# A change to a kernel

A Trainium2 kernel in Tile. Each change is traced through the code before it is run; then its result is given, and at the end why.

## The inputs

From the reference program:

~~~python
D_MODEL = 2048
BATCH = 1
SEQ = 256
DEPTH = 1
N_BRANCH = 3
NORM_EPS = 1e-6
POOL_WINDOWS = (2, 4, 8, 16)
POOL_GROUPS = 4
POOL_WIDTH = D_MODEL // 2
POOL_GROUP_DIM = POOL_WIDTH // POOL_GROUPS
SSM_INNER = D_MODEL
SSM_HEAD_DIM = 64
SSM_HEADS = SSM_INNER // SSM_HEAD_DIM
SSM_GROUPS = 4
SSM_HEADS_PER_GROUP = SSM_HEADS // SSM_GROUPS
SSM_STATE = 128
SSM_CONV = 4
SSM_CONV_DIM = SSM_INNER + 2 * SSM_GROUPS * SSM_STATE
SSM_CHUNK = 128
SC_WIDTH = D_MODEL // 2
SC_KERNEL = 3
IN_SPLITS = (POOL_WIDTH, POOL_WIDTH, SSM_INNER, SSM_CONV_DIM, SSM_HEADS, SC_WIDTH, SC_WIDTH, SC_WIDTH, SC_WIDTH, N_BRANCH * D_MODEL)
IN_PROJ_DIM = 2 * POOL_WIDTH + SSM_INNER + SSM_CONV_DIM + SSM_HEADS + 4 * SC_WIDTH + N_BRANCH * D_MODEL
kernel_name = 'hybrid_pool_ssd_shortconv_gated_merge'
_first_inputs = setup_inputs
_narrow_inputs = setup_inputs
~~~

The reference program's inputs, by name, type and shape:

~~~text
x: float32 [1, 256, 2048]
norm_w: float32 [1, 2048]
w_in: float32 [1, 2048, 17440]
b_gate: float32 [1, 6144]
pool_w: float32 [1, 4, 256, 256]
pool_scale: float32 [1, 1024]
ssm_conv_w: float32 [1, 4, 3072]
ssm_conv_b: float32 [1, 3072]
ssm_dt_bias: float32 [1, 32]
ssm_a_log: float32 [1, 32]
ssm_d: float32 [1, 32]
ssm_norm_w: float32 [1, 2048]
sc_conv_w: float32 [1, 3, 1024]
w_br_pool: float32 [1, 1024, 2048]
w_br_ssm: float32 [1, 2048, 2048]
w_br_conv: float32 [1, 1024, 2048]
w_out: float32 [1, 2048, 2048]
final_norm_w: float32 [2048]
~~~

## The kernel

This version passes the check below.

~~~python
from contextlib import ExitStack
import numpy as np
import concourse.bass as bass
import concourse.tile as tile
from concourse import mybir
from concourse._compat import with_exitstack
F32 = mybir.dt.float32
F32R = mybir.dt.float32r
AF = mybir.ActivationFunctionType
ALU = mybir.AluOpType
PSUM = bass.MemoryType.PSUM
P = 128
D = 2048
SEQ = 256
KT = D // P
WIN = (2, 4, 8, 16)
EPS = 1e-6
O_PU, O_PG, O_Z, O_XBC, O_DT = 0, 1024, 2048, 4096, 7168
O_CB, O_CC, O_CV, O_CG, O_GATE = 7200, 8224, 9248, 10272, 11296
IN_CHUNKS = (
    [("z", 0, [(O_DT, 32), (O_Z, 384)])]
    + [("z", i, [(O_Z + 384 + 416 * (i - 1), 416)]) for i in range(1, 5)]
    + [("xbc", j, [(O_XBC + 256 * j, 256)]) for j in (8, 9, 10, 11, 0, 1, 2, 3, 4, 5, 6, 7)]
    + [(s, j, [(o + 256 * j, 256)]) for s, o in (("pu", O_PU), ("pg", O_PG)) for j in range(4)]
    + [("gate", n, [(O_GATE + 512 * n, 512)]) for n in range(4)]
    + [(s, j, [(o + 256 * j, 256)]) for j in range(4) for s, o in (("cv", O_CV), ("cc", O_CC), ("cg", O_CG), ("cb", O_CB))]
    + [("gate", 4 * b + n, [(O_GATE + 2048 * b + 512 * n, 512)]) for b in (2, 1) for n in range(4)]
)
FIRST = (1, 1, 2, 2, 2, 2, 2, 2, 2)
OUT_CHUNKS = (512, 512, 512, 256, 256)
def pieces(n, kt):
    per = 1024 // n
    return (per,) * (kt // per)
def in_layout():
    where, off = {}, 0
    for c, (s, j, cols) in enumerate(IN_CHUNKS):
        n, k0, ps = sum(w for _, w in cols), 0, []
        for kts in FIRST if c == 0 else pieces(n, KT):
            ps.append((off, k0, kts))
            off += P * kts * n
            k0 += kts
        where[s, j] = (n, ps)
    return where, off
def chunk_layout(k, widths):
    res, off = [], 0
    for n in widths:
        k0, ps = 0, []
        for kts in pieces(n, k):
            ps.append((off, k0, kts))
            off += P * kts * n
            k0 += kts
        res.append((n, ps))
    return res
S_PS, S_CW, S_CB, S_SC = 0, 8, 104, 128
S_DTB, S_AL, S_D, S_INV, S_END = 152, 184, 216, 248, 312
C_ID, C_U, C_V, C_ONE, C_END = 0, 128, 256, 384, 512
@with_exitstack
def body(ctx, tc, x, xT, w_in, w_bp, w_bs, w_bc, w_o, pool_w, rows, smalls, consts, out):
    nc = tc.nc
    V, A, T, G = nc.vector, nc.scalar, nc.tensor, nc.gpsimd
    dma = nc.sync.dma_start
    one = ctx.enter_context(tc.tile_pool(name="one", bufs=1))
    wp = ctx.enter_context(tc.tile_pool(name="wp", bufs=3))
    g4 = ctx.enter_context(tc.tile_pool(name="g4", bufs=16))
    s2 = ctx.enter_context(tc.tile_pool(name="s2", bufs=2))
    pmm = ctx.enter_context(tc.tile_pool(name="pmm", bufs=4, space=PSUM))
    ptp = ctx.enter_context(tc.tile_pool(name="ptp", bufs=2, space=PSUM))
    pss = ctx.enter_context(tc.tile_pool(name="pss", bufs=2, space=PSUM))
    drm = ctx.enter_context(tc.tile_pool(name="drm", bufs=1, space=bass.MemoryType.DRAM))
    def g4t(name, shape=(P, 2, 512), dt=F32):
        return g4.tile(list(shape), dt, name=name, tag="g4")
    def s2t(name, bufs=2, dt=F32):
        return s2.tile([P, 512], dt, name=name, tag=name, bufs=bufs)
    def s1t(name, bufs=2):
        return s2.tile([P, SEQ], F32, name=name, tag=name, bufs=bufs)
    warm = s2t("sg")
    G.memset(warm, 0.0)
    wps = pss.tile([P, 512], F32, name="warm", tag="ss")
    for n in (512, 512, 256):
        T.matmul(wps[:, :n], warm[:, :P], warm[:, :n], start=True, stop=True)
    def load_split(src, off, kts, n, keep=False):
        raw = wp.tile([P, 1024], F32, name="raw", tag="raw", bufs=4)
        m = kts * n
        dma(out=raw[:, :m], in_=src[off:off + P * m].rearrange("(p m) -> p m", p=P))
        pool, th, tl = (g4, "g4", "g4") if keep else (wp, "wh", "wl")
        wh = pool.tile([P, 1024], F32R, name="wh", tag=th)
        wl = pool.tile([P, 1024], F32R, name="wl", tag=tl)
        with tc.high_priority(4000):
            A.activation(wh[:, :m], raw[:, :m], AF.Copy)
            V.tensor_tensor(out=wl[:, :m], in0=raw[:, :m], in1=wh[:, :m].bitcast(F32), op=ALU.subtract)
        return [w[:, :m].rearrange("p (k n) -> p k n", k=kts) for w in (wh, wl)]
    def pmm2():
        return [pmm.tile([P, 512], F32, name="acc", tag="acc") for _ in range(2)]
    def mm3(acc, hi, lo, wh, wl, n, first, last):
        T.matmul(acc[:, :n], hi, wh, start=first, stop=False)
        T.matmul(acc[:, :n], hi, wl, start=False, stop=False)
        T.matmul(acc[:, :n], lo, wh, start=False, stop=last)
    def tokens(src, n, ps, parts, kt, before=None):
        acc = pmm2()
        for off, k0, kts in ps:
            if before is not None:
                before(k0, kts)
            wh, wl = load_split(src, off, kts, n)
            for j in range(kts):
                hi, lo = parts(k0 + j)
                for t in range(2):
                    ts = slice(t * P, (t + 1) * P)
                    mm3(acc[t], hi[:, ts], lo[:, ts], wh[:, j], wl[:, j], n, k0 + j == 0, k0 + j == kt - 1)
        return acc
    def mmw(acc, wh, wl, hl, first, last):
        a, h = acc.rearrange("p (i s) -> p i s", i=2), hl.rearrange("p i s -> p (i s)")
        if not last:
            T.matmul(acc, wh, h, start=first, stop=False)
        T.matmul(a[:, 1], wl, hl[:, 0], start=False, stop=False)
        if last:
            T.matmul(acc, wh, h, start=False, stop=True)
    def channels(src, ps, hl, kt, acc):
        for off, k0, kts in ps:
            wh, wl = load_split(src, off, kts, SEQ)
            for j in range(kts):
                for b in range(2):
                    bs = slice(b * P, (b + 1) * P)
                    mmw(acc[b], wh[:, j, bs], wl[:, j, bs], hl[:, k0 + j], k0 + j == 0, k0 + j == kt - 1)
        return acc
    def whole(dst, acc):
        half = s1t("half", 2)
        A.copy(half, acc[:, SEQ:])
        V.tensor_tensor(out=dst, in0=acc[:, :SEQ], in1=half, op=ALU.add)
    where, _ = in_layout()
    xw = one.tile([P, KT + KT * SEQ], F32, name="xw", tag="yA")
    hl = one.tile([P, KT, 2, SEQ], F32R, name="hl", tag="hl")
    sqs = one.tile([P, SEQ], F32, name="sqs")
    def xk(k):
        return xw[:, KT + k * SEQ:KT + (k + 1) * SEQ]
    def load_h(k0, kts):
        a, b = KT + k0 * SEQ if k0 else 0, KT + (k0 + kts) * SEQ
        dma(out=xw[:, a:b], in_=xT[:, a:b])
        for k in range(k0, k0 + kts):
            A.activation(hl[:, k, 0], xk(k), AF.Copy, scale=xw[:, k:k + 1])
            V.scalar_tensor_tensor(out=hl[:, k, 1], in0=xk(k), scalar=xw[:, k:k + 1], in1=hl[:, k, 0].bitcast(F32), op0=ALU.mult, op1=ALU.subtract)
            if k == 0:
                A.activation(sqs, xk(k), AF.Square)
            else:
                sq = s1t("cin")
                A.activation(sq, xk(k), AF.Square)
                G.tensor_tensor(out=sqs, in0=sqs, in1=sq, op=ALU.add)
    def hparts(k):
        return hl[:, k, 0], hl[:, k, 1]
    def in_tokens(s, j, before=None):
        n, ps = where[s, j]
        return tokens(w_in, n, ps, hparts, KT, before)
    def in_channels(s, j):
        return channels(w_in, where[s, j][1], hl, KT, pmm2())
    zacc = [in_tokens("z", 0, load_h)]
    sm = one.tile([P, S_END], F32, name="sm")
    dma(out=sm, in_=smalls)
    cst = one.tile([P, C_END], F32, name="cst")
    dma(out=cst, in_=consts)
    ident, U, Vm, ones = (cst[:, c:c + P] for c in (C_ID, C_U, C_V, C_ONE))
    identr = one.tile([P, P], F32R, name="identr")
    V.tensor_copy(identr, ident)
    mhalf = one.tile([P, 1], F32, name="mhalf")
    G.memset(mhalf, -0.5)
    def rsqrt_mean(dst, ssum, n):
        V.tensor_scalar(dst, ssum, 1.0 / n, EPS, op0=ALU.mult, op1=ALU.add)
        G.tensor_tensor(out=dst, in0=dst, in1=mhalf.broadcast_to(list(dst.shape)), op=ALU.pow)
    rstd = one.tile([P, 2], F32, name="rstd")
    rrow = one.tile([P, SEQ], F32, name="rrow")
    ssq = pss.tile([P, 512], F32, name="ssq", tag="ss")
    for t in range(2):
        T.matmul(ssq[:, SEQ + t:SEQ + t + 1], sqs[:, t * P:(t + 1) * P], ones[:, :1], start=True, stop=True)
    rsqrt_mean(rstd, ssq[:, SEQ:SEQ + 2], D)
    for t in range(2):
        diag = s1t("sgc")
        V.tensor_scalar(diag[:, :P], ident, rstd[:, t:t + 1], None, op0=ALU.mult)
        T.matmul(ssq[:, t * P:(t + 1) * P], ones, diag[:, :P], start=True, stop=True)
    V.tensor_copy(rrow, ssq[:, :SEQ])
    zacc.append(in_tokens("z", 1))
    for k in range(KT):
        hk = s1t("ac")
        V.scalar_tensor_tensor(out=hk, in0=xk(k), scalar=xw[:, k:k + 1], in1=rrow, op0=ALU.mult, op1=ALU.mult)
        A.activation(hl[:, k, 0], hk, AF.Copy)
        V.tensor_tensor(out=hl[:, k, 1], in0=hk, in1=hl[:, k, 0].bitcast(F32), op=ALU.subtract)
    sz = [g4t(f"sz{g}") for g in range(4)]
    dtr = one.tile([P, 2, 32], F32, name="dtr")
    done = 0
    for i in range(5):
        acc = zacc[i] if i < 2 else in_tokens("z", i)
        skip, n = (32, 416) if i == 0 else (0, 416)
        for t in range(2):
            r = rstd[:, t:t + 1] if i < 2 else 1.0
            if i == 0:
                V.scalar_tensor_tensor(out=dtr[:, t], in0=acc[t][:, :32], scalar=r, in1=sm[:, S_DTB:S_DTB + 32], op0=ALU.mult, op1=ALU.add)
            sg = s2t("sg")
            A.activation(sg[:, :n - skip], acc[t][:, skip:n], AF.Sigmoid, scale=r)
            lo = done
            while lo < done + n - skip:
                hi = min(done + n - skip, (lo // 512 + 1) * 512)
                V.scalar_tensor_tensor(out=sz[lo // 512][:, t, lo % 512:lo % 512 + hi - lo], in0=acc[t][:, skip + lo - done:skip + hi - done], scalar=r, in1=sg[:, lo - done:hi - done], op0=ALU.mult, op1=ALU.mult)
                lo = hi
        done += n - skip
    e, u, q, dt, la = (one.tile([P, 2, 32], F32, name=f"dt_{k}") for k in ("e", "u", "q", "dt", "la"))
    V.scalar_tensor_tensor(out=e, in0=dtr, scalar=-1.0, in1=dtr, op0=ALU.mult, op1=ALU.min)
    A.activation(e, e, AF.Exp)
    ea = one.tile([P, 32], F32, name="ea")
    A.activation(ea, sm[:, S_AL:S_AL + 32], AF.Exp)
    V.tensor_scalar(u, e, 2.0, None, op0=ALU.add)
    V.reciprocal(u, u)
    V.tensor_tensor(out=e, in0=e, in1=u, op=ALU.mult)
    V.tensor_tensor(out=u, in0=e, in1=e, op=ALU.mult)
    V.tensor_scalar(q, u, 1.0 / 17.0, None, op0=ALU.mult)
    for m in (15, 13, 11, 9, 7, 5, 3):
        V.scalar_tensor_tensor(out=q, in0=q, scalar=1.0 / m, in1=u, op0=ALU.add, op1=ALU.mult)
    V.scalar_tensor_tensor(out=q, in0=q, scalar=1.0, in1=e, op0=ALU.add, op1=ALU.mult)
    V.tensor_scalar(u, dtr, 0.0, None, op0=ALU.max)
    V.scalar_tensor_tensor(out=dt, in0=q, scalar=2.0, in1=u, op0=ALU.mult, op1=ALU.add)
    for t in range(2):
        V.scalar_tensor_tensor(out=la[:, t], in0=dt[:, t], scalar=-1.0, in1=ea, op0=ALU.mult, op1=ALU.mult)
    cps = pss.tile([P, 2, P], F32, name="cps", tag="ss")
    for t in range(2):
        T.matmul(cps[:32, t], la[:, t], U, start=True, stop=True)
    cumT = one.tile([32, 2, P], F32, name="cumT")
    V.tensor_copy(cumT, cps[:32])
    cumd = drm.tile([2, 32, P], F32, name="cumd")
    dma(out=cumd.rearrange("t h l -> h t l"), in_=cumT)
    dps = pss.tile([P, 4, 32], F32, name="dps", tag="ss")
    for t in range(2):
        T.transpose(out=dps[:, t], in_=cumT[:, t], identity=ident[:32, :32])
    T.matmul(dps[:, 2], Vm, la[:, 0], start=True, stop=True)
    T.matmul(dps[:, 3], U, la[:, 1], start=True, stop=True)
    cum = one.tile([P, 2, 32], F32, name="cum")
    V.tensor_copy(cum, dps[:, :2])
    dec = one.tile([P, 2, 32], F32, name="dec")
    A.activation(dec, dps[:, 2:], AF.Exp)
    def conv(acc, xin, taps, bias):
        if bias is None:
            A.activation(acc, xin, AF.Copy, scale=taps[-1])
        else:
            A.activation(acc, xin, AF.Identity, scale=taps[-1], bias=bias)
        for back in range(1, len(taps)):
            V.scalar_tensor_tensor(out=acc[:, back:], in0=xin[:, :SEQ - back], scalar=taps[-1 - back], in1=acc[:, back:], op0=ALU.mult, op1=ALU.add)
    xs = [g4t(f"xs{g}") for g in range(4)]
    BT = g4t("BT", (P, 4, SEQ))
    CT = g4t("CT", (P, 4, SEQ))
    def xbc(j):
        acc = in_channels("xbc", j)
        tp = None if j >= 8 else ptp.tile([P, 2, 2, P], F32, name="tpx", tag="tp")
        for b in range(2):
            blk = 2 * j + b
            cin, ac, sg = s1t("cin"), s1t("ac"), s1t("sgc")
            whole(cin, acc[b])
            conv(ac, cin, [sm[:, S_CW + 4 * blk + i:S_CW + 4 * blk + i + 1] for i in range(4)], sm[:, S_CB + blk:S_CB + blk + 1])
            A.activation(sg, ac, AF.Sigmoid)
            o = s1t("xc") if j < 8 else (BT if j < 10 else CT)[:, blk % 4]
            V.tensor_tensor(out=o, in0=ac, in1=sg, op=ALU.mult)
            if j < 8:
                for t in range(2):
                    T.transpose(out=tp[:, t, b], in_=o[:, t * P:(t + 1) * P], identity=ident)
        if j < 8:
            c0 = 256 * (j % 2)
            A.copy(xs[j // 2][:, :, c0:c0 + 256], tp.rearrange("p t b c -> p t (b c)"))
    for j in (8, 9, 10, 11, 0, 1, 2, 3, 4, 5, 6, 7):
        xbc(j)
    def split_T(src, hiT, loT, t, nb=4):
        n = nb * P
        sh, sl = s2t("sh", 1, F32R), s2t("sl", 1, F32R)
        A.activation(sh[:, :n], src, AF.Copy)
        V.tensor_tensor(out=sl[:, :n], in0=src, in1=sh[:, :n].bitcast(F32), op=ALU.subtract)
        for part, dst, cp in ((sh, hiT, A.copy), (sl, loT, V.tensor_copy)):
            tp = ptp.tile([P, 512], F32, name="tp", tag="tp")
            for b in range(nb):
                T.transpose(out=tp[:, b * P:(b + 1) * P].bitcast(F32R), in_=part[:, b * P:(b + 1) * P], identity=identr)
            cp(dst[:, :, t * P:(t + 1) * P], tp[:, :n].rearrange("p (b s) -> p b s", b=nb))
    def heads(ap, t, h0, nh, w):
        return ap[:, t, h0:h0 + nh].unsqueeze(2).broadcast_to([P, nh, w])
    def by_head(ap):
        return ap.rearrange("p (h d) -> p h d", h=8)
    yTs = [None] * 4
    carry = {}
    def ssd(g, t):
        h0 = 8 * g
        if t == 0:
            cb = pss.tile([P, 512], F32, name="cb", tag="ss")
            T.matmul(cb[:, :SEQ], BT[:, g, :P], CT[:, g, :], start=True, stop=True)
            T.matmul(cb[:, SEQ:SEQ + P], BT[:, g, P:], CT[:, g, P:], start=True, stop=True)
            mcb = s2.tile([P, 3, P], F32, name="mcb", tag="mcb", bufs=1)
            V.tensor_tensor(out=mcb[:, 0], in0=cb[:, :P], in1=U, op=ALU.mult)
            V.tensor_tensor(out=mcb[:, 1], in0=cb[:, SEQ:SEQ + P], in1=U, op=ALU.mult)
            V.tensor_copy(mcb[:, 2], cb[:, P:SEQ])
            yTs[g] = (g4t("yh", (P, 4, SEQ), F32R), g4t("yl", (P, 4, SEQ), F32R))
            nw = s2t("nw", bufs=2)
            dma(out=nw, in_=rows[0:1, 512 * g:512 * (g + 1)].broadcast_to([P, 512]))
            xde = s2t("xde", 1)
            carry[g] = mcb, nw, xde
        mcb, nw, xde = carry[g]
        gm = s2.tile([P, 8, P], F32, name="gm", tag="gm", bufs=2)
        dma(out=gm, in_=cumd[t:t + 1, h0:h0 + 8].broadcast_to([P, 8, P]))
        for h in range(8):
            V.tensor_scalar(gm[:, h], gm[:, h], cum[:, t, h0 + h:h0 + h + 1], 0.0, op0=ALU.subtract, op1=ALU.min)
        A.activation(gm, gm, AF.Exp)
        V.tensor_tensor(out=gm, in0=gm, in1=mcb[:, t].unsqueeze(1).broadcast_to([P, 8, P]), op=ALU.mult)
        xg = by_head(xs[g][:, t])
        xd = s2t("xd", 1)
        V.tensor_tensor(out=by_head(xd), in0=xg, in1=heads(dt, t, h0, 8, 64), op=ALU.mult)
        yp = pss.tile([P, 512], F32, name="yp", tag="ss")
        for h in range(8):
            T.matmul(yp[:, 64 * h:64 * h + 64], gm[:, h], xd[:, 64 * h:64 * h + 64], start=True, stop=True)
        y = s2t("y", 1)
        V.tensor_tensor(out=by_head(y), in0=xg, in1=sm[:, S_D + h0:S_D + h0 + 8].unsqueeze(2).broadcast_to([P, 8, 64]), op=ALU.mult)
        V.tensor_tensor(out=y, in0=yp, in1=y, op=ALU.add)
        if t == 0:
            V.tensor_tensor(out=by_head(xde), in0=by_head(xd), in1=heads(dec, 0, h0, 8, 64), op=ALU.mult)
        else:
            yo = pss.tile([P, 512], F32, name="yo", tag="ss")
            T.matmul(yo, mcb[:, 2], xde, start=True, stop=True)
            yf = s2t("yf", bufs=1)
            V.tensor_tensor(out=by_head(yf), in0=by_head(yo), in1=heads(dec, 1, h0, 8, 64), op=ALU.mult)
            V.tensor_tensor(out=y, in0=y, in1=yf, op=ALU.add)
        V.tensor_tensor(out=y, in0=y, in1=sz[g][:, t], op=ALU.mult)
        sy = s2.tile([P, 1], F32, name="sy", tag="sy", bufs=4)
        jk = s2t("yf", bufs=1)
        A.activation(jk, y, AF.Square, accum_out=sy)
        rsqrt_mean(sy, sy, 512)
        V.scalar_tensor_tensor(out=y, in0=y, scalar=sy, in1=nw, op0=ALU.mult, op1=ALU.mult)
        split_T(y, *yTs[g], t)
    todo = [(g, t) for g in range(4) for t in range(2)]
    def some_ssd(n):
        for _ in range(n):
            if todo:
                ssd(*todo.pop(0))
    PAD = max(WIN)
    win = [one.tile([P, 2, PAD + SEQ], F32, name=f"win{i}") for i in range(3)]
    for w in win:
        G.memset(w[:, :, :PAD], 0.0)
    dhl = []
    for g, w in enumerate(WIN):
        acc = in_channels("pu", g)
        u0 = win[0]
        for b in range(2):
            whole(u0[:, b, PAD:], acc[b])
        s, back, i = u0, 1, 1
        while back < w:
            nxt = win[i]
            V.tensor_tensor(out=nxt[:, :, PAD:], in0=s[:, :, PAD:], in1=s[:, :, PAD - back:PAD + SEQ - back], op=ALU.add)
            s, back, i = nxt, 2 * back, 3 - i
        inv = sm[:, S_INV + 16 * g:S_INV + 16 * g + w].unsqueeze(1).broadcast_to([P, 2, w])
        dd = win[i][:, :, PAD:]
        V.tensor_tensor(out=dd[:, :, :w], in0=s[:, :, PAD:PAD + w], in1=inv, op=ALU.mult)
        V.tensor_tensor(out=dd[:, :, :w], in0=dd[:, :, :w], in1=u0[:, :, PAD:PAD + w], op=ALU.subtract)
        V.scalar_tensor_tensor(out=dd[:, :, w:], in0=s[:, :, PAD + w:], scalar=1.0 / w, in1=u0[:, :, PAD + w:], op0=ALU.mult, op1=ALU.subtract)
        dh = g4t("dhl", (P, 2, 2, SEQ), F32R)
        A.activation(dh[:, :, 0], dd, AF.Copy)
        V.tensor_tensor(out=dh[:, :, 1], in0=dd, in1=dh[:, :, 0].bitcast(F32), op=ALU.subtract)
        dhl.append(dh)
        some_ssd(1)
    def to_parts(yhl, k, y):
        A.activation(yhl[:, 0, k], y, AF.Copy)
        V.tensor_tensor(out=yhl[:, 1, k], in0=y, in1=yhl[:, 0, k].bitcast(F32), op=ALU.subtract)
    yp8 = one.tile([P, 2, 8, SEQ], F32R, name="yp8", tag="yA")
    for g in range(4):
        acc = in_channels("pg", g)
        yq = channels(pool_w, [(g * P * 512, 0, 2)], dhl[g], 2, [pss.tile([P, 512], F32, name="yq", tag="ss") for _ in range(2)])
        for b in range(2):
            k = 2 * g + b
            pg, sg, yv = s1t("cin"), s1t("sgc"), s1t("ac")
            whole(pg, acc[b])
            A.activation(sg, pg, AF.Sigmoid)
            V.tensor_tensor(out=pg, in0=pg, in1=sg, op=ALU.mult)
            whole(yv, yq[b])
            V.scalar_tensor_tensor(out=yv, in0=yv, scalar=sm[:, S_PS + k:S_PS + k + 1], in1=pg, op0=ALU.mult, op1=ALU.mult)
            to_parts(yp8, k, yv)
        some_ssd(1)
    mg = [None] * 4
    def gate(b, n, dst):
        acc = in_tokens("gate", 4 * b + n)
        br = s2t("nw", bufs=2)
        dma(out=br, in_=rows[2:3, 2048 * b + 512 * n:2048 * b + 512 * (n + 1)].broadcast_to([P, 512]))
        for t in range(2):
            V.tensor_tensor(out=dst[:, t], in0=acc[t], in1=br, op=ALU.add)
            A.activation(dst[:, t], dst[:, t], AF.Sigmoid)
    def project(src, n, kt, parts):
        w, ps = chunk_layout(kt, (512,) * 4)[n]
        return tokens(src, w, ps, parts, kt)
    for n in range(4):
        mg[n] = g4t(f"mg{n}")
        gate(0, n, mg[n])
        acc = project(w_bp, n, 8, lambda k: (yp8[:, 0, k], yp8[:, 1, k]))
        for t in range(2):
            V.tensor_tensor(out=mg[n][:, t], in0=acc[t], in1=mg[n][:, t], op=ALU.mult)
        some_ssd(1)
    some_ssd(8)
    yc8 = one.tile([P, 2, 8, SEQ], F32R, name="yc8", tag="yA")
    for j in range(4):
        vs = [s1t("cin"), s1t("cin")]
        for b, acc in enumerate(in_channels("cv", j)):
            whole(vs[b], acc)
        cs = [s1t("xc"), s1t("xc")]
        for b, acc in enumerate(in_channels("cc", j)):
            cp = s1t("sgc")
            whole(cp, acc)
            V.tensor_tensor(out=vs[b], in0=vs[b], in1=cp, op=ALU.mult)
            k = 2 * j + b
            conv(cs[b], vs[b], [sm[:, S_SC + 3 * k + i:S_SC + 3 * k + i + 1] for i in range(3)], None)
        for b, acc in enumerate(in_channels("cg", j)):
            gp, sg = s1t("ac"), s1t("sgc")
            whole(gp, acc)
            A.activation(sg, gp, AF.Sigmoid)
            V.tensor_tensor(out=gp, in0=gp, in1=sg, op=ALU.mult)
            V.tensor_tensor(out=cs[b], in0=cs[b], in1=gp, op=ALU.mult)
        for b, acc in enumerate(in_channels("cb", j)):
            bp = s1t("ac")
            whole(bp, acc)
            V.tensor_tensor(out=cs[b], in0=cs[b], in1=bp, op=ALU.mult)
            to_parts(yc8, 2 * j + b, cs[b])
    for n in range(4):
        sg = g4t("sg2")
        gate(2, n, sg)
        acc = project(w_bc, n, 8, lambda k: (yc8[:, 0, k], yc8[:, 1, k]))
        for t in range(2):
            V.tensor_tensor(out=sg[:, t], in0=acc[t], in1=sg[:, t], op=ALU.mult)
            V.tensor_tensor(out=mg[n][:, t], in0=mg[n][:, t], in1=sg[:, t], op=ALU.add)
    sgs = []
    for n in range(4):
        sgs.append(g4t(f"sgs{n}"))
        gate(1, n, sgs[n])
    mT = one.tile([P, 2, KT, SEQ], F32R, name="mT", tag="hl")
    for n in range(4):
        acc = project(w_bs, n, 16, lambda k: (yTs[k // 4][0][:, k % 4], yTs[k // 4][1][:, k % 4]))
        for t in range(2):
            V.tensor_tensor(out=sgs[n][:, t], in0=acc[t], in1=sgs[n][:, t], op=ALU.mult)
            V.tensor_tensor(out=mg[n][:, t], in0=mg[n][:, t], in1=sgs[n][:, t], op=ALU.add)
            split_T(mg[n][:, t], mT[:, 0, 4 * n:4 * n + 4], mT[:, 1, 4 * n:4 * n + 4], t)
    nch = len(OUT_CHUNKS)
    sso = one.tile([P, 2, nch], F32, name="sso")
    ss2 = one.tile([P, 2], F32, name="ss2")
    xo = [g4t(f"xo{i}", (P, 1024)) for i in range(4)]
    def xo_at(t, c0, n):
        return xo[2 * t + c0 // 1024][:, c0 % 1024:c0 % 1024 + n]
    def residual(acc, t, i, c0, n, xt, fr):
        o = xo_at(t, c0, n)
        V.tensor_tensor(out=o, in0=acc[:, :n], in1=xt[:, t, :n], op=ALU.add)
        jk = s2t("sg")
        A.activation(jk[:, :n], o, AF.Square, accum_out=sso[:, t, i:i + 1])
        if fr is not None:
            V.tensor_tensor(out=o, in0=o, in1=fr[:, :n], op=ALU.mult)
    def finish(t, fr, c_last):
        V.reduce_sum(out=ss2[:, t:t + 1], in_=sso[:, t, :], axis=mybir.AxisListType.X)
        rsqrt_mean(ss2[:, t:t + 1], ss2[:, t:t + 1], D)
        r = ss2[:, t:t + 1]
        for c0, n, eng in ((0, 512, 0), (512, 512, 1), (1024, 512, 0), (1536, c_last - 1536, 1)):
            o = xo_at(t, c0, n)
            if eng == 0:
                V.tensor_scalar(o, o, r, None, op0=ALU.mult)
            else:
                A.activation(o, o, AF.Copy, scale=r)
            if c0 < 1536:
                dma(out=out[t * P:(t + 1) * P, c0:c0 + n], in_=o)
        o = xo_at(t, c_last, D - c_last)
        V.scalar_tensor_tensor(out=o, in0=o, scalar=r, in1=fr[:, :D - c_last], op0=ALU.mult, op1=ALU.mult)
        dma(out=out[t * P:(t + 1) * P, 1536:], in_=xo_at(t, 1536, 512))
    c0 = 0
    for i, (n, ps) in enumerate(chunk_layout(KT, OUT_CHUNKS)):
        fr = s2t("nw", bufs=2)
        dma(out=fr[:, :n], in_=rows[3:4, c0:c0 + n].broadcast_to([P, n]))
        xt = g4t("xt")
        dma(out=xt[:, :, :n], in_=x.rearrange("(t p) d -> p t d", t=2)[:, :, c0:c0 + n])
        if i < nch - 1:
            acc = tokens(w_o, n, ps, lambda k: (mT[:, 0, k], mT[:, 1, k]), KT)
            for t in range(2):
                residual(acc[t], t, i, c0, n, xt, fr)
        else:
            acc = pmm2()
            ws = [load_split(w_o, off, kts, n, True) for off, _, kts in ps]
            for t in range(2):
                ts = slice(t * P, (t + 1) * P)
                for (wh, wl), (_, k0, kts) in zip(ws, ps):
                    for j in range(kts):
                        k = k0 + j
                        mm3(acc[t], mT[:, 0, k, ts], mT[:, 1, k, ts], wh[:, j], wl[:, j], n, k == 0, k == KT - 1)
                residual(acc[t], t, i, c0, n, xt, None)
                finish(t, fr, c0)
        c0 += n
def kernel(x, norm_w, w_in, b_gate, pool_w, pool_scale, ssm_conv_w, ssm_conv_b, ssm_dt_bias, ssm_a_log, ssm_d, ssm_norm_w, sc_conv_w, w_br_pool, w_br_ssm, w_br_conv, w_out, final_norm_w):
    import concourse.bacc as bacc
    from concourse.bass_utils import run_bass_kernel_spmd
    def chunks(w, widths):
        kt = w.shape[0] // P
        res, c0 = np.empty(w.size, np.float32), 0
        for n, ps in chunk_layout(kt, widths):
            for off, k0, kts in ps:
                res[off:off + P * kts * n] = w[k0 * P:(k0 + kts) * P, c0:c0 + n].reshape(kts, P, n).transpose(1, 0, 2).reshape(-1)
            c0 += n
        return res
    a = {k: np.asarray(v) for k, v in dict(x=x, norm_w=norm_w, w_in=w_in, b_gate=b_gate, pool_w=pool_w, pool_scale=pool_scale, ssm_conv_w=ssm_conv_w, ssm_conv_b=ssm_conv_b, ssm_dt_bias=ssm_dt_bias, ssm_a_log=ssm_a_log, ssm_d=ssm_d, ssm_norm_w=ssm_norm_w, sc_conv_w=sc_conv_w, w_br_pool=w_br_pool, w_br_ssm=w_br_ssm, w_br_conv=w_br_conv, w_out=w_out, final_norm_w=final_norm_w).items()}
    x2 = np.ascontiguousarray(a["x"][0])
    wi = a["w_in"][0]
    where, total = in_layout()
    flat = np.empty(total, np.float32)
    for s, j, cols in IN_CHUNKS:
        n, ps = where[s, j]
        w = np.concatenate([wi[:, c:c + m] for c, m in cols], axis=1).reshape(KT, P, n)
        for off, k0, kts in ps:
            flat[off:off + P * kts * n] = w[k0:k0 + kts].transpose(1, 0, 2).reshape(-1)
    def lanes(v, n):
        return v.reshape(n, P).T
    def same(v):
        return np.broadcast_to(v.reshape(1, -1), (P, v.size))
    inv = np.float32(1.0) / np.minimum(np.arange(1, 17)[None, :], np.array(WIN)[:, None]).astype(np.float32)
    smalls = np.concatenate(
        [
            lanes(a["pool_scale"][0], 8),
            a["ssm_conv_w"][0].reshape(4, 24, P).transpose(2, 1, 0).reshape(P, 96),
            lanes(a["ssm_conv_b"][0], 24),
            a["sc_conv_w"][0].reshape(3, 8, P).transpose(2, 1, 0).reshape(P, 24),
            same(a["ssm_dt_bias"][0]),
            same(a["ssm_a_log"][0]),
            same(a["ssm_d"][0]),
            same(inv),
        ],
        axis=1,
    )
    rows = np.zeros((4, 6144), np.float32)
    rows[0, :2048] = a["ssm_norm_w"][0]
    rows[1, :1024] = a["pool_scale"][0]
    rows[2] = a["b_gate"][0]
    rows[3, :2048] = a["final_norm_w"]
    k, l = np.arange(P)[:, None], np.arange(P)[None, :]
    consts = np.concatenate([np.eye(P), k <= l, k > l, np.ones((P, P))], axis=1).astype(np.float32)
    arrays = {
        "x_tok": x2,
        "x_chn": np.concatenate([lanes(a["norm_w"][0], KT), x2.T.reshape(KT, P, SEQ).transpose(1, 0, 2).reshape(P, KT * SEQ)], axis=1),
        "w_in_c": flat,
        "w_bp_c": chunks(a["w_br_pool"][0], (512,) * 4),
        "w_bs_c": chunks(a["w_br_ssm"][0], (512,) * 4),
        "w_bc_c": chunks(a["w_br_conv"][0], (512,) * 4),
        "w_o_c": chunks(a["w_out"][0], OUT_CHUNKS),
        "pool_w_c": np.ascontiguousarray(a["pool_w"][0].reshape(4, 2, P, 256).transpose(0, 2, 1, 3)).reshape(-1),
        "rows": rows,
        "smalls": np.ascontiguousarray(smalls),
        "consts": np.ascontiguousarray(consts),
    }
    nc = bacc.Bacc("TRN2", target_bir_lowering=False, num_devices=1)
    args = [nc.dram_tensor(n, v.shape, F32, kind="ExternalInput").ap() for n, v in arrays.items()]
    args.append(nc.dram_tensor("out", (SEQ, D), F32, kind="ExternalOutput").ap())
    with tile.TileContext(nc) as tc:
        body(tc, *args)
    r = run_bass_kernel_spmd(nc, [arrays], core_ids=[0])
    return r.results[0]["out"].reshape(1, SEQ, D)
~~~

## The check

Each version is built for the chip and then run in the instruction-level simulator with its race detector on. The run must end, and the outputs must be finite and agree with the reference within bounds. A version can fail by a data race, a semaphore race, a deadlock, NaN or inf, wrong values, a read of memory that it has not written, or a refusal by the build. The simulator fills memory that was never written with NaN and refuses most reads of bytes that still belong to an earlier tile. Tile gives a tile its slot at its first write; tiles of one tag take their slots in the order in which the code first writes them, while other ready work may be reordered; a deadlock over slots is found when the kernel is built. The race detector takes semaphore waits and drains, with what follows from them, as order. Queue order serves between TensorE's matmuls and transposes, except in the row-tile case below; on another engine it does not order a compute instruction's write after an earlier compute instruction's read, whatever the distance. It also counts as data races, when nothing orders them, two engines on one PSUM bank and 32-partition quadrant, reads included; two matmuls from different row tiles of one tiling mode into one bank and quadrant; and two Pool instructions in which different Q7 cores both read or both write the same 16 partitions, the cores being counted from each operand's start partition. A wait on an engine's compute instruction covers its earlier compute instructions. Most reads of SBUF or PSUM bytes last written under another tensor's name are refused, padding included.

## Change 1, to the kernel above

~~~diff
--- before.py
+++ after.py
@@ -157,8 +157,6 @@
     cst = one.tile([P, C_END], F32, name="cst")
     dma(out=cst, in_=consts)
     ident, U, Vm, ones = (cst[:, c:c + P] for c in (C_ID, C_U, C_V, C_ONE))
-    identr = one.tile([P, P], F32R, name="identr")
-    V.tensor_copy(identr, ident)
     mhalf = one.tile([P, 1], F32, name="mhalf")
     G.memset(mhalf, -0.5)
     def rsqrt_mean(dst, ssum, n):
@@ -242,35 +240,37 @@
     xs = [g4t(f"xs{g}") for g in range(4)]
     BT = g4t("BT", (P, 4, SEQ))
     CT = g4t("CT", (P, 4, SEQ))
-    def xbc(j):
+    def xbc(j, late):
         acc = in_channels("xbc", j)
-        tp = None if j >= 8 else ptp.tile([P, 2, 2, P], F32, name="tpx", tag="tp")
+        late()
+        outs = []
         for b in range(2):
             blk = 2 * j + b
             cin, ac, sg = s1t("cin"), s1t("ac"), s1t("sgc")
             whole(cin, acc[b])
             conv(ac, cin, [sm[:, S_CW + 4 * blk + i:S_CW + 4 * blk + i + 1] for i in range(4)], sm[:, S_CB + blk:S_CB + blk + 1])
             A.activation(sg, ac, AF.Sigmoid)
-            o = s1t("xc") if j < 8 else (BT if j < 10 else CT)[:, blk % 4]
+            o = s1t("xc", 3) if j < 8 else (BT if j < 10 else CT)[:, blk % 4]
             V.tensor_tensor(out=o, in0=ac, in1=sg, op=ALU.mult)
-            if j < 8:
+            outs.append(o)
+        def to_tokens():
+            tp = ptp.tile([P, 2, 2, P], F32, name="tpx", tag="tp")
+            for b in range(2):
                 for t in range(2):
-                    T.transpose(out=tp[:, t, b], in_=o[:, t * P:(t + 1) * P], identity=ident)
-        if j < 8:
+                    T.transpose(out=tp[:, t, b], in_=outs[b][:, t * P:(t + 1) * P], identity=ident)
             c0 = 256 * (j % 2)
             A.copy(xs[j // 2][:, :, c0:c0 + 256], tp.rearrange("p t b c -> p t (b c)"))
+        return to_tokens if j < 8 else lambda: None
+    late = lambda: None
     for j in (8, 9, 10, 11, 0, 1, 2, 3, 4, 5, 6, 7):
-        xbc(j)
-    def split_T(src, hiT, loT, t, nb=4):
-        n = nb * P
-        sh, sl = s2t("sh", 1, F32R), s2t("sl", 1, F32R)
-        A.activation(sh[:, :n], src, AF.Copy)
-        V.tensor_tensor(out=sl[:, :n], in0=src, in1=sh[:, :n].bitcast(F32), op=ALU.subtract)
-        for part, dst, cp in ((sh, hiT, A.copy), (sl, loT, V.tensor_copy)):
-            tp = ptp.tile([P, 512], F32, name="tp", tag="tp")
-            for b in range(nb):
-                T.transpose(out=tp[:, b * P:(b + 1) * P].bitcast(F32R), in_=part[:, b * P:(b + 1) * P], identity=identr)
-            cp(dst[:, :, t * P:(t + 1) * P], tp[:, :n].rearrange("p (b s) -> p b s", b=nb))
+        late = xbc(j, late)
+    def split_T(src, hiT, loT, t):
+        tp = ptp.tile([P, 4, P], F32, name="tp", tag="tp")
+        for b in range(4):
+            T.transpose(out=tp[:, b], in_=src[:, b * P:(b + 1) * P], identity=ident)
+        hi, lo = (d[:, :, t * P:(t + 1) * P] for d in (hiT, loT))
+        A.activation(hi, tp, AF.Copy)
+        V.tensor_tensor(out=lo, in0=tp, in1=hi.bitcast(F32), op=ALU.subtract)
     def heads(ap, t, h0, nh, w):
         return ap[:, t, h0:h0 + nh].unsqueeze(2).broadcast_to([P, nh, w])
     def by_head(ap):
@@ -300,13 +300,14 @@
         A.activation(gm, gm, AF.Exp)
         V.tensor_tensor(out=gm, in0=gm, in1=mcb[:, t].unsqueeze(1).broadcast_to([P, 8, P]), op=ALU.mult)
         xg = by_head(xs[g][:, t])
-        xd = s2t("xd", 1)
+        xd = s2t("xd")
         V.tensor_tensor(out=by_head(xd), in0=xg, in1=heads(dt, t, h0, 8, 64), op=ALU.mult)
+        y = s2t("y")
+        V.tensor_tensor(out=by_head(y), in0=xg, in1=sm[:, S_D + h0:S_D + h0 + 8].unsqueeze(2).broadcast_to([P, 8, 64]), op=ALU.mult)
+        yield
         yp = pss.tile([P, 512], F32, name="yp", tag="ss")
         for h in range(8):
             T.matmul(yp[:, 64 * h:64 * h + 64], gm[:, h], xd[:, 64 * h:64 * h + 64], start=True, stop=True)
-        y = s2t("y", 1)
-        V.tensor_tensor(out=by_head(y), in0=xg, in1=sm[:, S_D + h0:S_D + h0 + 8].unsqueeze(2).broadcast_to([P, 8, 64]), op=ALU.mult)
         V.tensor_tensor(out=y, in0=yp, in1=y, op=ALU.add)
         if t == 0:
             V.tensor_tensor(out=by_head(xde), in0=by_head(xd), in1=heads(dec, 0, h0, 8, 64), op=ALU.mult)
@@ -322,12 +323,16 @@
         A.activation(jk, y, AF.Square, accum_out=sy)
         rsqrt_mean(sy, sy, 512)
         V.scalar_tensor_tensor(out=y, in0=y, scalar=sy, in1=nw, op0=ALU.mult, op1=ALU.mult)
+        yield
         split_T(y, *yTs[g], t)
-    todo = [(g, t) for g in range(4) for t in range(2)]
-    def some_ssd(n):
-        for _ in range(n):
-            if todo:
-                ssd(*todo.pop(0))
+    todo = [ssd(g, t) for g in range(4) for t in range(2)]
+    begun = []
+    def step_ssd():
+        begun.extend(todo[:1])
+        del todo[:1]
+        for s in list(begun):
+            if next(s, begun) is begun:
+                begun.remove(s)
     PAD = max(WIN)
     win = [one.tile([P, 2, PAD + SEQ], F32, name=f"win{i}") for i in range(3)]
     for w in win:
@@ -335,6 +340,8 @@
     dhl = []
     for g, w in enumerate(WIN):
         acc = in_channels("pu", g)
+        if g == 0:
+            late()
         u0 = win[0]
         for b in range(2):
             whole(u0[:, b, PAD:], acc[b])
@@ -352,7 +359,6 @@
         A.activation(dh[:, :, 0], dd, AF.Copy)
         V.tensor_tensor(out=dh[:, :, 1], in0=dd, in1=dh[:, :, 0].bitcast(F32), op=ALU.subtract)
         dhl.append(dh)
-        some_ssd(1)
     def to_parts(yhl, k, y):
         A.activation(yhl[:, 0, k], y, AF.Copy)
         V.tensor_tensor(out=yhl[:, 1, k], in0=y, in1=yhl[:, 0, k].bitcast(F32), op=ALU.subtract)
@@ -369,7 +375,6 @@
             whole(yv, yq[b])
             V.scalar_tensor_tensor(out=yv, in0=yv, scalar=sm[:, S_PS + k:S_PS + k + 1], in1=pg, op0=ALU.mult, op1=ALU.mult)
             to_parts(yp8, k, yv)
-        some_ssd(1)
     mg = [None] * 4
     def gate(b, n, dst):
         acc = in_tokens("gate", 4 * b + n)
@@ -384,17 +389,19 @@
     for n in range(4):
         mg[n] = g4t(f"mg{n}")
         gate(0, n, mg[n])
+        step_ssd()
         acc = project(w_bp, n, 8, lambda k: (yp8[:, 0, k], yp8[:, 1, k]))
         for t in range(2):
             V.tensor_tensor(out=mg[n][:, t], in0=acc[t], in1=mg[n][:, t], op=ALU.mult)
-        some_ssd(1)
-    some_ssd(8)
+        step_ssd()
+    step_ssd()
+    step_ssd()
     yc8 = one.tile([P, 2, 8, SEQ], F32R, name="yc8", tag="yA")
     for j in range(4):
         vs = [s1t("cin"), s1t("cin")]
         for b, acc in enumerate(in_channels("cv", j)):
             whole(vs[b], acc)
-        cs = [s1t("xc"), s1t("xc")]
+        cs = [s1t("xc", 3), s1t("xc", 3)]
         for b, acc in enumerate(in_channels("cc", j)):
             cp = s1t("sgc")
             whole(cp, acc)
@@ -424,12 +431,16 @@
         sgs.append(g4t(f"sgs{n}"))
         gate(1, n, sgs[n])
     mT = one.tile([P, 2, KT, SEQ], F32R, name="mT", tag="hl")
+    def merged(n):
+        for t in range(2):
+            split_T(mg[n][:, t], mT[:, 0, 4 * n:4 * n + 4], mT[:, 1, 4 * n:4 * n + 4], t)
     for n in range(4):
         acc = project(w_bs, n, 16, lambda k: (yTs[k // 4][0][:, k % 4], yTs[k // 4][1][:, k % 4]))
+        if n:
+            merged(n - 1)
         for t in range(2):
             V.tensor_tensor(out=sgs[n][:, t], in0=acc[t], in1=sgs[n][:, t], op=ALU.mult)
             V.tensor_tensor(out=mg[n][:, t], in0=mg[n][:, t], in1=sgs[n][:, t], op=ALU.add)
-            split_T(mg[n][:, t], mT[:, 0, 4 * n:4 * n + 4], mT[:, 1, 4 * n:4 * n + 4], t)
     nch = len(OUT_CHUNKS)
     sso = one.tile([P, 2, nch], F32, name="sso")
     ss2 = one.tile([P, 2], F32, name="ss2")
@@ -465,7 +476,8 @@
         xt = g4t("xt")
         dma(out=xt[:, :, :n], in_=x.rearrange("(t p) d -> p t d", t=2)[:, :, c0:c0 + n])
         if i < nch - 1:
-            acc = tokens(w_o, n, ps, lambda k: (mT[:, 0, k], mT[:, 1, k]), KT)
+            last = lambda k0, kts: merged(3) if i == 0 and k0 == 12 else None
+            acc = tokens(w_o, n, ps, lambda k: (mT[:, 0, k], mT[:, 1, k]), KT, last)
             for t in range(2):
                 residual(acc[t], t, i, c0, n, xt, fr)
         else:
~~~

### Trace

1. The hunks in order.
 - `identr` (512 B) and its copy go.
 - `xbc(j, late)` returns a closure `to_tokens`. It allocates the `tp` PSUM tile and does the transposes later. Tag `xc` goes from 2 to 3 slots.
 - `split_T` transposes F32 `src` with `ident` into one `tp` bank, then writes `hi` (ScalarE) and `lo` (VectorE) from it. Tags `sh` and `sl` go.
 - `ssd` becomes a generator with two yields. `xd` and `y` get 2 slots, and the first write of `y` moves before the first yield.
 - `todo`/`begun`/`step_ssd` replace `some_ssd`, and the calls in the `pu` and `pg` loops go.
 - `late()` is called at `pu` g=0. Ten `step_ssd()` calls sit in and after the `w_bp` loop.
 - `cs` uses `xc` with 3 slots.
 - `merged(n)` is delayed by one trip, and `merged(3)` runs inside `tokens` of output chunk 0.

2. Name `identr`: its only reader was the old `split_T`, and the new one uses `ident`, a slice of `cst` written by the `consts` load. No dangling name remains.

3. Does each `to_tokens` run exactly once, before `xs` is read? For j=8..11 the returned closure does nothing. At j=0 the incoming `late` is that empty one, and `xbc(0)` returns a real closure. At j=1 `late()` runs closure 0 after the channel matmuls, writing `xs[0][:, :, 0:256]`. A middle trip, j=4, runs closure 3: `xs[1]`, c0=256. The loop ends holding closure 7, which `if g == 0: late()` runs, filling `xs[3]` columns 256 to 511. `outs`, `j` and `c0` belong to one call of `xbc`, so the closures do not alias. All of this precedes the first `step_ssd`.

4. Slots of `xc`: `late()` comes before the two new `o` tiles of its call, so at most two are live in code order, against three slots. The later `cs` pair also needs two. The `tpx` tile is allocated inside the closure and read by the following `A.copy`, so tag `tp` never holds more than one open tile in code order.

5. The new `split_T`. `tp` is [128, 4, 128] F32 = 2048 B, one bank. The four transposes fill disjoint 128-column ranges. The Trainium skill's PSUM page says a start flag clears bits over the bank, not data, so the earlier blocks survive. Source, identity and output are all F32, so no dtype mix arises. `hi` is `d[:, :, t*P:(t+1)*P]`, shape [128, 4, 128], equal to `tp`. `hi.bitcast(F32)` keeps the element size.

6. Can ScalarE and VectorE read the `tp` bank at once? The PSUM page counts two reads as a collision. Here `V.tensor_tensor(out=lo, in0=tp, in1=hi.bitcast(F32), ...)` reads `hi`, which `A.activation(hi, tp, AF.Copy)` writes, so VectorE waits for ScalarE's completion. VectorE has just one PSUM input. The values match the old ones: transpose then split equals split then transpose.

7. Does the generator driver finish all eight items? Each has three stages. `next(s, begun) is begun` is false on a yield (None) and true on exhaustion; iteration uses a copy, so removal is safe. Item m (from 0) runs its stages at steps m+1, m+2 and m+3. Item 7 ends at step 10. The calls number 4·2 + 2 = 10. All finish, with older items first within a step.

8. Carried tiles `mcb` and `xde`, one slot each. `mcb` of g is written at step 2g+1 and last read by item (g,1) in stage 2, step 2g+3. The `mcb` of g+1 is first written in stage 1 of the same step, but after the older item in list order: for g=0, step 3 runs (0,0) stage 3, (0,1) stage 2, then (1,0) stage 1. One live `mcb`, so no cycle. `xde` of g is written at step 2g+2 and read at 2g+3; the next write is at 2g+4. `carry[g]` is set one step before item (g,1) reads it.

9. `y` is written at step m+1 and last read by the transposes at m+3. Item m+2 writes its `y` at step m+3 after item m's stage 3, so two are live with two slots. `xd` spans stages 1 and 2 only, and so does `gm`. `yf` opens and closes within stage 2.

10. Tag `nw`, two slots, shared with `br` of `gate`. Order: br0, nw0 (step 1), br1, nw1 (step 3), br2, and so on. When br1 comes, br0 has been read. When nw1 comes, nw0 was read by (0,1) stage 2 just before. Never more than two are needed.

11. Tag `g4`, 16 slots, in code order. After `xbc`: four `sz`, `BT`, `CT`, four `xs` = 10. The four `dhl` make 14, and all are released in the `pg` loop. mg0 and mg1 make 12; `xs[0]` is last read at step 2, leaving 11. At step 3 `yh` and `yl` of g=0 are written: 13. Step 5: `sz[0]` and `xs[1]` have gone, mg2 has come, plus two = 14. Step 7: 15, since `sz[1]` and `xs[2]` have gone and mg3 has come. `BT` and `CT` end at step 7. Step 9: `sz[3]`, four `mg`, eight parts = 13. The later four `sgs` give 16 exactly, after each `sg2` ends.

12. Tag `g4` at the tail: the first `xt` now comes before `merged(3)`, with mg3 still live. All `yh`/`yl` and `sgs` have been read, so room is ample. `xo` is first written only in `residual`.

13. Is `mT` complete before use? `merged(0..2)` run in trips n=1..3. For chunk 0, n=512 gives two k-tiles per piece, k0 = 0, 2, ..., 14, so `k0 == 12` is met once, before the matmuls reading k=12. It fills k=12 to 15. Those transposes go into a `tp` bank, not the open `acc` banks, so their start flags do not touch the accumulation. `mT`'s slot follows `hl`, last read by the gate calls.

14. `pss`, two banks: in a step `yp`, perhaps `yo`, then `cb`, each read shortly after in code order. In stage 2 with t=1, `yp` is read before `yo` is allocated. No excess.

15. SBUF space, bytes per partition.
 - `one`, new: 16448 + 32768 + 1024 + 1248 + 2048 + 32 + 32 + 1024 + 256 + 1280 + 128 + 1024 + 512 + 6528 + 64 + 32 = 64448.
 - `wp`: 16384 + 24576 = 40960. `g4`: 65536.
 - `s2`: sg 4096; half, cin, sgc, ac 8192; xc 3072; mcb 1536; gm 8192; nw 4096; xde 2048; xd 4096; y 4096; yf 2048; sy 128 = 41600.
 - Total 212544, against 224 − 16 KiB, about 212,800. It fits by about 250 bytes; growth over the earlier version is 512.

16. Weighing: no slot, order or value fault was found. The thinnest margin is the space, closed by the sum above unless something unseen takes over about 250 bytes. The riskiest new access is the double read of `tp`, closed by the `in1=hi.bitcast(F32)` dependency. The forecast is a pass.

Verdict before the run: it passes the check (chance of passing: 86 in 100).

### Result

The version passed the check.

## Why change 1 passed

A near version read memory that it had not written, or went out of bounds:

~~~text
RuntimeError: Attempt to read data for sbuf tensor xs3_1082 (id: 198) accessed memory that's partially uninitialized
~~~

From that version to this one:

~~~diff
--- before.py
+++ after.py
@@ -341,4 +341,6 @@
     for g, w in enumerate(WIN):
         acc = in_channels("pu", g)
+        if g == 0:
+            late()
         u0 = win[0]
         for b in range(2):
~~~

The change delays each token transpose by one trip. In `xbc`, `late()` runs the closure left by the previous call, so after `late = xbc(j, late)` with j=7 the closure for block 7 is still pending. That closure alone writes `xs[3][:, :, 256:512]`; closure 6, run inside `xbc(7)`, filled columns 0 to 255. The first reads of `xs[3]` come through `xg = by_head(xs[g][:, t])` in item (3, 0), which starts at the seventh `step_ssd()`.

The lines `if g == 0:` / `late()` in the `pu` loop run it, once and before any `step_ssd()`. The near version lacks just these two lines, and its message names `xs3` as "partially uninitialized", matching a tile with half its columns written. The reading instruction is not named; likely it is the `xd` product or the `y` product of item (3, 0).

The deciding rule, from the check and the message, is that most reads of memory never written are refused. In the kernel before the change, each `xbc(j)` with j below 8 copied into `xs` in its own call, so nothing was pending after the loop.

On a chip. No chip run of this version is shown, and a pass in the simulator leaves that open.

The trace in hindsight. The forecast was right. Step 3 decided it: it counted the closures, found that "The loop ends holding closure 7, which `if g == 0: late()` runs, filling `xs[3]` columns 256 to 511", and placed this before the first `step_ssd`. The near run confirms that fact. The recounts agree: ten driver calls, at most 16 `g4` slots, 212544 bytes with about 250 to spare. The pass also settles the doubt of step 16 about space for this build. Step 16 ranked the two reads of `tp` as riskiest; the near run shows the pending closure breaking when its call is missing. No step rested on a left-out line or a guess.

To carry over. When work is deferred by one loop trip through a returned closure, count the closures made against the calls made, and find the call after the loop that runs the last one before its output is read.
